# A change to a kernel

A Trainium2 kernel in raw Bass. Each change is traced through the code before it is run; then its result is given, and at the end why.

## The inputs

From the reference program:

~~~python
D_MODEL = 1024
BATCH = 1
SEQ = 512
DEPTH = 2
D_MIX = D_MODEL
D_CONV = D_MIX // 4
D_LRU = D_MIX // 4
D_ATTN = D_MIX // 2
CONV_KERNEL = 31
LRU_HEADS = 4
LRU_HEAD_DIM = D_LRU // LRU_HEADS
LRU_CONV = 4
LRU_C = 8.0
HEAD_DIM = 64
N_Q_HEADS = D_ATTN // HEAD_DIM
N_KV_HEADS = 2
GQA_REP = N_Q_HEADS // N_KV_HEADS
KV_DIM = N_KV_HEADS * HEAD_DIM
WINDOW = 128
BLOCK = 128
REL_BUCKETS = 32
REL_MAX_DIST = 128
D_FF = 2816
ALPHA = (2.0 * DEPTH) ** 0.25
BETA = (8.0 * DEPTH) ** -0.25
LN_EPS = 1e-5
D_IN = 2 * D_CONV + 2 * D_LRU + D_ATTN + 2 * KV_DIM
DEPTH_2 = 1
CTX_LEN = 256
GRID_W = 64
CHUNK = 128
ROWS_PER_CHUNK = CHUNK // GRID_W
EPS = 1e-6
SSD_HEAD_DIM = 64
SSD_HEADS = D_MODEL // SSD_HEAD_DIM
SSD_WIDTH = SSD_HEADS * SSD_HEAD_DIM
SSD_GROUPS = 4
SSD_STATE = 128
SSD_CONV = 3
DT_MIN = 0.001
DT_MAX = 0.1
GN = SSD_GROUPS * SSD_STATE
N_XBC = SSD_WIDTH + 2 * GN
N_SCAN = N_XBC + 2 * SSD_HEADS
MLP_WIDTH = D_MODEL
MLP_GROUP_DIM = 128
N_EXPERTS = 16
def setup_inputs(seed=0):
    out = dict(first_inputs(seed))
    for name, value in second_inputs(seed + 1).items():
        if name != "x":
            out[name + "_2"] = value
    return out
def setup_inputs(seed=0):
    import zlib
    import numpy as np
    out = dict(_drawn_inputs(seed))
    spreads = {}
    factors = {'lru_bx': 8.0, 'attn_sinks': 6.59, 'c_ctx_2': 2.76, 'd_skip_2': 8.0}
    for name, (base, spread) in spreads.items():
        noise = np.random.default_rng([zlib.crc32(name.encode()), seed]).standard_normal(out[name].shape)
        drawn = base * np.exp(spread * noise) if base else spread * noise
        out[name] = __import__('jax').numpy.asarray(drawn.astype(out[name].dtype))
    for name, factor in factors.items():
        out[name] = (out[name] * factor).astype(out[name].dtype)
    return out
~~~

## The kernel

This version passes the check below. Parts that the changes do not touch are left out, as marked.

~~~python
import concourse.bass as bass
from concourse import mybir
from contextlib import ExitStack
import numpy as np
def first_block_program(nc, d, mem):
    f32 = mybir.dt.float32
    ALU, ACT, AX = mybir.AluOpType, mybir.ActivationFunctionType, mybir.AxisListType
    ALPHA = (2.0 * 2) ** 0.25
    L, KT, FT, T = 2, 8, 22, 512
    HEADS, WIN = 8, 128
    SLOTS, HT, HK = 4, T // 2, FT // 2
    ctx = ExitStack()
    with ctx:
        arena, psum, scratch = mem["arena"], mem["psum"], mem["scratch"]
# ... lines 15 to 25 left out
        def sem(name):
            return mem["sem"](name)
# ... lines 28 to 33 left out
        ring = [place(2048) for _ in range(SLOTS)]
        wsum_at = cursor[0]
# ... lines 36 to 78 left out
        x_tok = yT.rearrange("p a b -> p (a b)").rearrange("p (t n) -> p t n", n=KT * 128)
# ... lines 80 to 87 left out
        x_sum = r_flat.rearrange("p (c k h t) -> p c k h t", c=2, k=4, h=2)
# ... lines 89 to 108 left out
        T1, B11, T3, B21, B22, T2, T4 = range(7)
# ... lines 110 to 128 left out
        s1, s2 = s12[:, 0, :, :], s12[:, 1, :, :]
# ... lines 130 to 153 left out
        bank_free = [sem("bank_free0"), sem("bank_free1")]
        set_free = [sem("set_free0"), sem("set_free1")]
        unit_done, x_ready, silu_done = sem("unit_done"), sem("x_ready"), sem("silu_done")
# ... lines 157 to 171 left out
        out_sums, y_sums, out_first, out_free, out_res = map(
            sem, ("out_sums", "y_sums", "out_first", "out_free", "out_res"))
# ... lines 174 to 226 left out
            def tiles(w):
                return w.rearrange("(k p) c -> p k c", p=128)
# ... lines 229 to 412 left out
        def _(pe):
# ... lines 414 to 677 left out
            def ffn(f):
# ... lines 679 to 688 left out
                for u in range(DOWN):
# ... lines 690 to 698 left out
                    wv, sv = w_blocks(g % SLOTS, n), w_sums(side_of(f, u), n)
# ... lines 700 to 790 left out
            def mixer(l):
# ... lines 792 to 802 left out
                def unit(n, j0=0, j1=KT):
                    side, g = n % 2, mix_at(l) + n
                    if j0 == 0:
                        pe.wait_ge(w_ready[g % SLOTS], landed(g))
                        if n in (4, 5):
                            pe.wait_ge(bank_free[side], l * BF + 1)
                        elif n >= 6:
                            pe.wait_ge(bank_free[side], l * BF + n // 2)
                        if n == 13:
                            pe.wait_ge(s_used, l * 4 + 4)
                    w = ring[g % SLOTS][:, 0:KT * 128].rearrange("p (k c) -> p k c", c=128)
                    for j in range(j0, j1):
                        k = NORM_ORDER[j]
                        mm = pe.matmul(bank(mix_bank(l, n)), w[:, k, :], xT[:, k, :],
                                       start=(j == 0), stop=(j == KT - 1))
                    if j1 == KT:
                        mm.then_inc(unit_done, 1)
                def out_product(p, x):
                    b0, slot = pair_set(p), pair_at(l, p) % SLOTS
                    wv, sv = o_blocks(slot), w_sums((p + 1) % 2, 4)
                    lo, hi = yT[:, 0:4, :], yT[:, 4:8, :]
                    b, c, w, right = {
# ... lines 825 to 938 left out
        def _(act):
# ... lines 940 to 1026 left out
            def ffn(f):
# ... lines 1028 to 1034 left out
                def silu(i):
# ... lines 1036 to 1040 left out
                    both = snaps[:, gate:gate + 2, 0:T]
# ... lines 1042 to 1178 left out
        def _(dve):
            def x_sums(k, ready):
                dve.wait_ge(x_ready, ready)
                lo, hi = xT[:, k, :].rearrange("p (h t) -> p h t", h=2), xT[:, k + 4, :]
# ... lines 1183 to 1234 left out
            def half_norm(n):
# ... lines 1236 to 1268 left out
                def minus_delta(h, k):
                    dve.wait_ge(h_delta, n * 4 + 2 * h + 2)
                    both = rT[:, k:k + 5:4, half(h)]
# ... lines 1272 to 1345 left out
            def sums(side, slot, n, loaded, done, wv=None, ready=sums_ready):
# ... lines 1347 to 1349 left out
                wv, sv = w_blocks(slot, n) if wv is None else wv, w_sums(side, n)
                a11, a12, a21, a22 = wv[:, 0, :, 0, :], wv[:, 1, :, 0, :], wv[:, 0, :, 1, :], wv[:, 1, :, 1, :]
# ... lines 1352 to 1415 left out
            def fine_sums(at, i, which):
                _, base = raw_of(at, i)
                first, step = (base, ada_slot_at + 512 - base) if which == 0 else (base + 2048, 512)
                def of(f2, d2):
                    at = first + f2 * 1024 + d2 * 256
                    return arena[:, at:at + 2 * step].rearrange("p (m s) -> p m s", s=step)[:, :, 0:256]
                a11, a12, a21, a22 = of(0, 0), of(0, 1), of(1, 0), of(1, 1)
                more = w_extra[:, 2 * which:2 * which + 2, :, :]
# ... lines 1424 to 1429 left out
            def unfold(f, i):
# ... lines 1431 to 1443 left out
                both = snaps[:, gate:gate + 2, 0:T]
# ... lines 1445 to 1453 left out
            def ffn(f):
                at = ffn_at(f)
                def hid_sums(part):
                    k0, n = PARTS[part]
                    def of(b, count=1, step=1):
                        return hid[:, b:b + (count - 1) * step + 1:step, k0:k0 + n, :]
# ... lines 1460 to 1577 left out
            def mixer(l):
# ... lines 1579 to 1623 left out
                def pair_sums(p, done):
# ... lines 1625 to 1702 left out
def second_mixer_program(nc, d, mem):
# ... lines 1704 to 1706 left out
    NT, NC, CH = 4, 2, 128
    H, G = 16, 4
    XS, BM, CM = 0, 8, 12
    ZC, UC, VC, GA, GB = 2080, 3104, 4128, 5152, 6176
    ctx = ExitStack()
    with ctx:
        arena, psum = mem["arena"], mem["psum"]
# ... lines 1714 to 1724 left out
        def sem(name):
            return mem["sem"]("m_" + name)
# ... lines 1727 to 1730 left out
        ring = [place(2048) for _ in range(2)]
# ... lines 1732 to 1736 left out
        wsum_at = cursor[0]
# ... lines 1738 to 1747 left out
        xm = place(KT, T)
# ... lines 1749 to 1753 left out
        x_tok = place(NT, 1024)
# ... lines 1755 to 1760 left out
        state = [place(NT, 1024) for _ in range(2)]
        scan_at = cursor[0]
        df, db, cf, cb = (place(2, 4, CH) for _ in range(4))
        before = arena[:, scan_at:scan_at + 4096]
# ... lines 1765 to 1767 left out
        sq_l = x_tok.rearrange("p a b -> p (a b)").rearrange("p (a b) -> p a b", b=T)
        v_tok = arena[:, b_tok_at:b_tok_at + NT * 1024].rearrange("p (a b) -> p a b", b=1024)
        uT = res
        sgu = state[1].rearrange("p a b -> p (a b)").rearrange("p (a b) -> p a b", b=T)
        sq_y = xbc[:, 0:8, :]
        x_flat = x_tok.rearrange("p a b -> p (a b)")
        merged = x_flat.rearrange("p (a b) -> p a b", b=T)
# ... lines 1775 to 1781 stand in the diff
        def z_at(n):
            return z_early[:, n, :] if n < 4 else z_s[:, n % 2, :]
# ... lines 1784 to 1787 left out
        HT = T // 2
        wsum = [arena[:, wsum_at + 1536 * i:wsum_at + 1536 * (i + 1)].rearrange("p (s k c) -> p s k c", s=3, c=128)
                for i in range(2)]
        blocks = [arena[:, scan_at + 1280 * i:scan_at + 1280 * (i + 1)].rearrange("p (b t) -> p b t", t=HT)
                  for i in range(4)]
# ... lines 1793 to 1799 stand in the diff
        T1, B11, T3, B21, B22, T2, T4 = range(7)
        PN1, PCB, PSN, PCW = 64, 80, 96, 112
# ... lines 1802 to 1805 left out
        names = ("ctx_in small_in wdt_in mean_ok ones_ok pads_ok consts ctx_tr ctx_t a_exp "
                 "unit_done sqc_ready varc_done zero_ok stdc_ready nc_ready xmc_ready sql_act sql_dve varl_done "
                 "stdl_ready rootl_ok spreadl rootc_ok spreadc nl_ready xml_ready dt_part_done dt_part_ok dt_mm dt_abs dt_exp dt_ok cum_done ac_ready w_ready2 tr_done "
# ... lines 1809 to 1821 stand in the diff
        assert wsum_at + 5120 <= xm_at
        joint_in = [sem("joint_in0"), sem("joint_in1"), sem("joint_in2")]
        lat_in = [sem("lat_in0"), sem("lat_in1"), sem("lat_in2")]
        lat_slots = [y[:, 0:4, :].rearrange("p a b -> p (a b)")] + ring
        second = state[1].rearrange("p a b -> p (a b)")
        lat_ws = [second[:, 1536 * i:1536 * (i + 1)].rearrange("p (s k c) -> p s k c", s=3, c=128) for i in range(2)]
        lat_t = [state[0][:, i, :].rearrange("p (k t) -> p k t", t=HT) for i in (1, 2, 3)]
        lat_t1, lat_t3, lat_t2 = lat_t
        lat_t4 = arena[:, scan_at + 3072:scan_at + 4096].rearrange("p (k t) -> p k t", t=HT)
# ... lines 1831 to 1833 left out
        def lat_a(j):
            return psum[:, 4 * (j % 2), 0:HT]
# ... lines 1836 to 1841 stand in the diff
        mem["expert_slots"] = [arena[:, at:at + 2048].rearrange("p (r c) -> p r c", r=2) for two in dead for at in two]
        mem["expert_in"] = [nc.alloc_semaphore(f"expert_in{i}") for i in range(len(mem["expert_slots"]))]
# ... lines 1844 to 1848 left out
        def _(sp):
            def slot_free(pair, side):
                sp.wait_ge(unit_done, 2 * pair + side + 1)
            def tiles(w):
                return w.rearrange("(k p) c -> p k c", p=128)
            def load(side, cols, sources):
                if len(sources) == 1:
                    to = ring[side][:, 0:KT * cols].rearrange("p (k c) -> p k c", c=cols)
                    for h in range(2):
                        sp.dma_start(to[:, 4 * h:4 * h + 4, :], tiles(sources[0](512 * h, 512)))\
                          .then_inc(w_ready[side], 16)
                else:
                    to = ring[side].rearrange("p (k c) -> p k c", c=cols)
                    for h in range(2):
                        sp.dma_start(to[:, KT * h:KT * h + KT, :], tiles(sources[h](0, 1024)))\
                          .then_inc(w_ready[side], 16)
            def of(name, c0, i, step, width):
                return lambda r, n: d[name][0, r:r + n, bass.ds(i * step + c0, width)]
            def single(pair0, n, c0, name="w_in_2"):
                with sp.Fori(0, n) as i:
                    for side in range(2):
                        slot_free(i + pair0, side)
                        load(side, 128, [of(name, c0 + side * 128, i, 256, 128)])
            single(LAT0, 1, 0)
            sp.dma_start(c_tok, d["ctx_2"][0].rearrange("(t p) n -> p t n", p=128)).then_inc(s["ctx_in"], 16)
            sp.dma_start(w_dt, tiles(d["w_in_2"][0, :, 2048:2080])).then_inc(s["wdt_in"], 16)
# ... lines 1875 to 1881 left out
            def lat_load(j):
                to = lat_blocks(j).rearrange("p d k f c -> p d k (f c)")
                for half in range(2):
                    src = d["w_in_2"][0, 512 * half:512 * half + 512, 512 + 256 * j:768 + 256 * j]
                    sp.dma_start(to[:, half, :, :], tiles(src)).then_inc(lat_in[j % 3], 16)
            single(CTX, 3, 0)
            sp.wait_ge(s["nc_ready"], KT)
            lat_load(0)
            single(CTX + 3, 3, 768)
            for side in range(2):
                slot_free(UA, side)
                lat_load(1 + side)
            for j in range(3, LP):
                sp.wait_ge(s["lat_done"], 7 * (j - 2))
# ... lines 1896 to 1898 left out
            for side in range(2):
                sp.wait_ge(s["lat_done"], 7 * (LP - 1 + side))
                load(side, 128, [of("w_in_2", UC + side * 128, 0, 0, 128)])
            single(UA + 1, 1, UC + 256)
# ... lines 1903 to 1910 stand in the diff
            sp.dma_start(bs_bc, d["b_s_2"][0].rearrange("g i -> (g i)").partition_broadcast(128))\
              .then_inc(s["ln_in"], 16)
            def joint_load(u, name, c0):
                if u:
                    sp.wait_ge(unit_done, JOINT + u)
                else:
                    sp.wait_ge(s["xbc_ready"], 12 + 16)
                    sp.wait_ge(s["z_ok"], 4)
                to = w_blocks(u).rearrange("p d k f c -> p d k (f c)")
                for half in range(2):
# ... lines 1921 to 1927 stand in the diff
            sp.wait_ge(s["mix_used"], 8)
            sp.wait_ge(s["res_out"], 16)
# ... lines 1930 to 1983 left out
        def _(pe):
            pe.sem_inc(unit_done, 2)
            pe.sem_inc(bank_free[0], 1)
            pe.sem_inc(bank_free[1], 1)
            def wait_unit(pair, side):
                pe.wait_ge(w_ready[side], pair * 32 + 32)
                pe.wait_ge(bank_free[side], pair + 1)
# ... lines 1991 to 2024 left out
            def lat_pair(j):
                wv, sv = lat_blocks(j), lat_ws[j % 2]
                def product(out, w, right, start):
                    for k in range(4):
                        mm = pe.matmul(out, w[:, k, :], right[:, k, :], start=(start and k == 0), stop=(k == 3),
                                       skip_group_check=True)
                    mm.then_inc(s["lat_done"], 1)
                pe.wait_ge(s["lat_sums"], j + 1)
                if j >= 2:
                    pe.wait_ge(s["lat_snap"], 5 * (j - 1))
                product(lat_a(j), wv[:, 0, :, 0, :], xm[:, 0:4, 0:HT], True)
                if j:
                    pe.wait_ge(s["lat_comb"], 3 * j)
                product(lat_b, sv[:, 0, :, :], lat_t1, True)
                pe.wait_ge(s["lat_snap"], 5 * j + 1)
# ... lines 2040 to 2043 left out
                pe.wait_ge(s["lat_snap"], 5 * j + 3)
# ... lines 2045 to 2066 left out
            def unit(m, x, ready=None):
                side = m % 2
                wait_unit(m // 2, side)
                for k in range(KT):
                    if ready is not None:
                        pe.wait_ge(ready, k + 1)
                    mm = pe.matmul(bank(side), ring[side][:, k * 128:(k + 1) * 128], x[:, k, :],
                                   start=(k == 0), stop=(k == KT - 1))
                mm.then_inc(unit_done, 1)
# ... lines 2076 to 2122 left out
            pe.wait_ge(bank_free[0], LAT1 + 1)
            pe.wait_ge(bank_free[1], LAT1 + 1)
            pe.wait_ge(s["lat_x"], 1)
# ... lines 2126 to 2134 left out
            pe.wait_ge(s["lat_snap"], 5 * (LP - 1))
            unit(UA * 2, xm)
            pe.wait_ge(s["lat_comb"], 3 * LP)
# ... lines 2138 to 2140 left out
            pe.wait_ge(bank_free[0], VP + 1)
            pe.wait_ge(bank_free[1], VP + 1)
# ... lines 2143 to 2157 left out
            def outputs(n):
# ... lines 2159 to 2161 left out
                for h in range(4):
# ... lines 2163 to 2165 left out
                    pe.matmul(out, state[0][:, c, cols], cf[:, b, h, :], start=False, stop=False)
                    mm = pe.matmul(out, state[1][:, c, cols], cb[:, b, h, :], start=False, stop=True)
                mm.then_inc(s["y_done"], 1)
            def v_half(j):
                n, half = j // 2, j % 2
                pair, side = VP + n // 2, n % 2
                wait_unit(pair, side)
                if n and half == 0:
                    pe.wait_ge(s["vh_free"], n)
                if n and half:
                    before = VP * 2 + n - 1
                    pe.wait_ge(bank_free[before % 2], before // 2 + 2)
                w = ring[side].rearrange("p (k c) -> p k c", c=256)
                for t in range(2):
                    tile = 2 * half + t
                    for k in range(KT):
                        mm = pe.matmul(psum[:, half, t * 256:(t + 1) * 256],
# ... lines 2183 to 2199 stand in the diff
            pe.wait_ge(s["ws_in_s"], 16)
            for r in range(2):
                for q in range(4):
# ... lines 2203 to 2214 left out
            def group_var(q):
                if q >= 2:
                    pe.wait_ge(s["gstd"], q - 1)
                for t in range(2):
# ... lines 2219 to 2234 stand in the diff
            pe.wait_ge(bank_free[0], MERGE + 1)
            pe.wait_ge(bank_free[1], MERGE + 1)
            def joint_unit(u, x, x_sum):
                m = u % 2
                wv, sv, b0 = w_blocks(u), wsum[m], 4 * m
                for k in range(4):
                    if u == 2:
                        pe.wait_ge(s["y_sums"], k + 1)
                    if u == 16:
# ... lines 2244 to 2252 stand in the diff
                                        (2, HT, wv[:, 0, k, 1, :], T3)):
                        mm = pe.matmul(psum[:, b0 + b, c:c + HT], w, right[xb], start=(k == 0 and c == 0),
                                       stop=(k == 3), skip_group_check=True)
                mm.then_inc(unit_done, 1)
# ... lines 2257 to 2263 stand in the diff
                else:
# ... lines 2265 to 2274 stand in the diff
        def _(act):
            def add_shift(dst, which, n_ready, out_ready):
# ... lines 2277 to 2280 left out
            def unit_copies(pair, pad, width):
                for side in range(2):
                    act.wait_ge(unit_done, pair * 2 + side + 3)
                    act.copy(pad[:, side, 1:1 + width], psum[:, side, 0:width]).then_inc(bank_free[side], 1)
            def unit_silus(pair, width, dst, tile):
                for side in range(2):
                    act.wait_ge(s["conv_done"], pair * 2 + side + 1)
                    act.activation(dst[:, tile + side, :], cv[:, side, 0:width], ACT.Silu,
# ... lines 2289 to 2301 left out
            def token_copies(n, round0):
                for r in range(3 * n):
                    act.wait_ge(s["tr_done"], round0 + r + 1)
                    c, part = r // 3, r % 3
                    to = x_tok[:, c, part * 512:(part + 1) * 512] if part < 2 else b_tok[:, c, :]
                    act.copy(to, bank(6 + r % 2)).then_inc(s["tr_used"], 1)
# ... lines 2308 to 2332 left out
            def lat_silu(j, side):
                act.wait_ge(s["conv_done"], (LAT1 + j) * 2 + side + 1)
                act.activation(xbc[:, 4 + 2 * j + side, :], cv[:, side, :], ACT.Silu,
                               bias=par(PCB + 4 + 2 * j + side)).then_inc(s["xbc_ready"], 1)
            def lat_copies(j):
                def copy(product, to, of):
                    act.wait_ge(s["lat_done"], 7 * j + product)
                    act.copy(to, of).then_inc(s["lat_snap"], 1)
                if j:
                    act.wait_ge(s["conv_done"], (LAT1 + j - 1) * 2 + 1)
# ... lines 2343 to 2359 left out
            def u_out(m, k):
                act.wait_ge(unit_done, m + 3)
                act.activation(uT[:, k, :], bank(m % 2), ACT.Gelu_apprx_tanh).then_inc(bank_free[m % 2], 1)
            for k in range(4):
                u_out(UA * 2 + k, k)
            def decay_matrices(n):
                c, g, b = n // G, n % G, n % 2
                act.wait_ge(s["tm_ready"], n + 1)
                if n >= 2:
                    act.wait_ge(s["y_done"], n - 1)
# ... lines 2370 to 2372 left out
                for way, m, ready in ((1, db, "fb_ready"), (0, df, "ff_ready")):
                    for h in range(4):
                        at = H * way + 4 * g + h
# ... lines 2376 to 2383 stand in the diff
            def square_y(n):
                act.wait_ge(s["z_ok"], n + 1)
                act.activation(sq_y[:, n, :], y[:, n, :], ACT.Square).then_inc(s["y_sq"], 1)
            decay_matrices(0)
            for n in range(NT * G):
                if n < 8:
                    at, half = n // 2, n % 2
                    if half:
                        act.wait_ge(unit_done, VP * 2 + at + 3)
                    else:
                        act.wait_ge(s["vh_done"], at + 1)
# ... lines 2395 to 2404 stand in the diff
                        act.activation(sq_v, v_tok[:, t, :], ACT.Square, accum_out=v_var[:, t:t + 1])
                        act.drain()
                if n == 8:
                    act.drain()
# ... lines 2409 to 2414 stand in the diff
            last.then_inc(s["ws_ok"], 1)
            act.activation(v_var, v_var, ACT.Sqrt, scale=1.0 / 1024, bias=eps6).then_inc(s["v_std"], 1)
# ... lines 2417 to 2422 left out
            silu_z(4)
            silu_z(5)
# ... lines 2425 to 2428 left out
            silu_z(6)
            silu_z(7)
# ... lines 2431 to 2434 left out
            for u in range(20):
                act.wait_ge(unit_done, JOINT + u + 3)
                act.copy(blocks[u % 4][:, 4, :], psum[:, 4 * (u % 2), 0:HT]).then_inc(s["first_ok"], 1)
                if u < 16 and u % 4 < 2:
                    act.wait_ge(s["collected0" if u % 2 == 0 else "collected1"], u // 2 + 1)
                    act.activation(blocks[u % 4][:, 0:4, :], blocks[u % 4][:, 0:4, :], ACT.Sigmoid)\
                       .then_inc(s["sig_ok"], 1)
        @block.vector
        def _(dve):
# ... lines 2444 to 2464 left out
            def scan_units(pair0, n, pad, width, tile0=0):
                for i in range(n):
                    for side in range(2):
                        dve.wait_ge(bank_free[side], i + pair0 + 2)
# ... lines 2469 to 2542 left out
            def lat_sums_of_x():
                lo, hi = xm[:, 0:4, :], xm[:, 4:8, :]
# ... lines 2545 to 2551 left out
                dve.tensor_tensor(lat_t4, hi[:, :, 0:HT], lat_t2, ALU.subtract).then_inc(s["lat_x"], 1)
            def lat_sums(j):
                dve.wait_ge(lat_in[j % 3], 32 * (j // 3) + 32)
                if j >= 2:
                    dve.wait_ge(s["lat_done"], 7 * (j - 1))
                wv, sv = lat_blocks(j), lat_ws[j % 2]
                a11, a12, a21, a22 = wv[:, 0, :, 0, :], wv[:, 1, :, 0, :], wv[:, 0, :, 1, :], wv[:, 1, :, 1, :]
# ... lines 2559 to 2563 left out
                dve.tensor_tensor(sv[:, 2, :, :], a12, sv[:, 1, :, :], ALU.subtract).then_inc(s["lat_sums"], 1)
            def lat_combine(j):
                for product, snap, to, more in ((4, 1, lat_pad(0, 0), lat_c), (5, 4, lat_pad(1, 1), lat_p5[j % 2]),
                                                (6, 4, lat_pad(0, 1), lat_b)):
                    dve.wait_ge(s["lat_done"], 7 * j + product)
                    dve.wait_ge(s["lat_snap"], 5 * j + snap)
                    dve.tensor_tensor(to, to, more, ALU.add).then_inc(s["lat_comb"], 1)
                dve.drain()
            def lat_conv(j):
                for side in range(2):
                    dve.wait_ge(s["xbc_ready"], 4 + 2 * LP + 2 * (j - 1) + side + 1)
                    if side:
                        dve.wait_ge(s["lat_snap"], 5 * j + 5)
# ... lines 2577 to 2642 left out
            def masked(n):
                b = n % 2
                dve.wait_ge(s["bc_done"], n + 1)
                if n >= 2:
                    dve.wait_ge(s["y_done"], n - 1)
# ... lines 2648 to 2663 left out
            def skip(n):
                c, g, b = n // G, n % G, n % 2
                chunk = slice(c * CH, (c + 1) * CH)
                dve.wait_ge(s["y_done"], n + 1)
                for t in range(2):
                    k = 2 * g + t
                    last = dve.scalar_tensor_tensor(out=y[:, k, chunk], in0=xbc[:, k, chunk],
                                                    scalar=d_skip[:, k:k + 1],
                                                    in1=psum[:, 4 + 3 * b, 256 + t * CH:256 + (t + 1) * CH],
# ... lines 2673 to 2680 stand in the diff
                    skip(n - 1)
# ... lines 2682 to 2687 stand in the diff
                    dve.tensor_reduce(v_sum[:, t:t + 2], v_tok[:, t:t + 2, :], AX.X, ALU.add)
                    dve.drain()
                    dve.tensor_scalar(v_sum[:, t:t + 2], v_sum[:, t:t + 2], 1.0 / 1024, None, ALU.mult)
# ... lines 2691 to 2697 left out
            skip(NT * G - 1)
            def gate_u(g):
# ... lines 2700 to 2704 left out
                dve.tensor_tensor(sgu[:, g, :], mixed[:, g % 2, :], uT[:, g, :], ALU.mult).then_inc(s["mix_used"], 1)
# ... lines 2706 to 2714 left out
            def right_sums(x, x_sum, k, ready):
                lo, hi = x[:, k, :].rearrange("p (h t) -> p h t", h=2), x[:, k + 4, :]
                dve.tensor_tensor(x_sum[:, 0, k, :, :], x[:, k:k + 5:4, HT:], lo, ALU.subtract)
                dve.drain()
                dve.tensor_tensor(x_sum[:, 1, k, 0, :], hi[:, HT:], x_sum[:, 0, k, 0, :], ALU.subtract)
                dve.drain()
                dve.tensor_tensor(x_sum[:, 1, k, 1, :], hi[:, 0:HT], x_sum[:, 1, k, 0, :], ALU.subtract)\
                   .then_inc(s[ready], 1)
            def weight_sums(u):
# ... lines 2724 to 2727 left out
                wv, sv = w_blocks(u), wsum[side]
                a11, a12, a21, a22 = wv[:, 0, :, 0, :], wv[:, 1, :, 0, :], wv[:, 0, :, 1, :], wv[:, 1, :, 1, :]
# ... lines 2730 to 2734 left out
                dve.tensor_tensor(sv[:, 2, :, :], a12, sv[:, 1, :, :], ALU.subtract).then_inc(s["sums_ok"], 1)
            def collect(u):
                m, out = u % 2, blocks[u % 4]
                ps = psum[:, 4 * m:4 * m + 4, :].rearrange("p b (h t) -> p (b h) t", h=2)
                dve.wait_ge(s["first_ok"], u + 1)
# ... lines 2740 to 2746 left out
                dve.tensor_tensor(out[:, 2:4, :], out[:, 3:4, :].to_broadcast([128, 2, HT]), ps[:, 3:5, :],
                                  ALU.add).then_inc(s["collected0" if m == 0 else "collected1"], 1)
# ... lines 2749 to 2756 left out
                                         in1=ln_w, op0=ALU.mult, op1=ALU.mult)
            dve.drain()
            dve.tensor_tensor(v_tok, v_tok, ln_b.unsqueeze(1).to_broadcast([128, NT, 1024]), ALU.add)\
# ... lines 2760 to 2767 stand in the diff
            gate_u(2)
# ... lines 2769 to 2776 stand in the diff
            weight_sums(0)
            gate_u(6)
            gate_u(7)
# ... lines 2780 to 2782 left out
            for k in range(2):
                right_sums(y, y_sum, k, "y_sums")
            norm_y(3)
            for u in range(20):
                collect(u)
                if u == 0:
                    weight_sums(2)
                    for k in range(2, 4):
                        right_sums(y, y_sum, k, "y_sums")
                    for k in range(4):
                        right_sums(sgu, sgu_sum, k, "sgu_sums")
# ... lines 2794 to 2803 left out
                elif u % 4 >= 2:
# ... lines 2805 to 2807 left out
                    dve.wait_ge(s["sig_ok"], 2 * j + u % 4 - 1)
# ... lines 2809 to 2820 left out
def experts_program(nc, d, mem):
    f32 = mybir.dt.float32
    ALU, ACT, AX = mybir.AluOpType, mybir.ActivationFunctionType, mybir.AxisListType
    KT, T, NT, E, CAP, D = 8, 512, 4, 16, 64, 1024
    PAIRS, SLOTS, UNITS = E // 2, 18, 24
    ctx = ExitStack()
    with ctx:
        arena, psum = mem["arena"], mem["psum"]
# ... lines 2829 to 2875 left out
        ring = mem["expert_slots"] + [two_rows(at + 2 * D * i) for at in late for i in range(2)]
# ... lines 2877 to 2888 left out
        s = {n: mem["sem"]("e_" + n) for n in (
# ... lines 2890 to 2894 left out
        w_ready = mem["expert_in"] + [mem["sem"](f"e_w_ready{i}") for i in range(len(mem["expert_in"]), SLOTS)]
# ... lines 2896 to 2901 left out
        def _(sp):
# ... lines 2903 to 2906 left out
            def load(n):
                q, u = n // UNITS, n % UNITS
                name, j, e = ("w_gate_2", "w_up_2", "w_down_2")[u // KT], u % KT // 2, u % 2
                src = d[name][0, 2 * q + e, j * 256:(j + 1) * 256, :]
                sp.dma_start(ring[n % SLOTS], src.rearrange("(p r) c -> p r c", r=2)).then_inc(w_ready[n % SLOTS], 16)
# ... lines 2912 to 3103 left out
        def _(act):
# ... lines 3105 to 3113 left out
            def rows_out(rounds):
                for r in rounds:
                    act.wait_ge(s["tok_tr"], r + 1)
                    to = res_tok[:, r // 2, :] if r < 2 * NT else gate_row
# ... lines 3118 to 3314 left out
def build(nc, d):
    f32 = mybir.dt.float32
    size = 53000
    scratch = nc.dram_tensor("band_scratch", (8, 128, 384), f32, kind="Internal").ap()
    d["res_scratch"] = nc.dram_tensor("residual_scratch", (128, 8, 512), f32, kind="Internal").ap()
    with ExitStack() as ctx:
        mem = {"arena": ctx.enter_context(nc.sbuf_tensor("arena", [128, size], f32)),
               "psum": ctx.enter_context(nc.psum_tensor("psum", [128, 8, 512], f32)),
               "scratch": scratch, "size": size}
        for program in (first_block_program, second_mixer_program, experts_program):
            sems = []
            def sem(name):
                sems.append(nc.alloc_semaphore(name))
                return sems[-1]
            mem["sem"] = sem
# ... lines 3330 to 3346 left out
~~~

## The check

Each version is built for the chip and then run in the instruction-level simulator with its race detector on. The run must end, and the outputs must be finite and agree with the reference within bounds. A version can fail by a data race, a semaphore race, a deadlock, NaN or inf, wrong values, a read of memory that it has not written, or a refusal by the build. The simulator fills memory that was never written with NaN and refuses most reads of bytes that still belong to an earlier tile.

## Change 1, to the kernel above

~~~diff
--- before.py
+++ after.py
@@ -1775,7 +1775,7 @@
         tail = xbc[:, 8:16, :].rearrange("p a b -> p (a b)")
         ln_w, ln_b, bs_bc = tail[:, 0:1024], tail[:, 1024:2048], tail[:, 2048:3072]
         ws_T = tail[:, 3072:4096].rearrange("p (g i) -> p g i", g=8)
-        sq_v = x_flat[:, 1024:2048]
+        sq_v = x_flat[:, 2048:3072]
         mixed = x_flat[:, 2048:3072].rearrange("p (s t) -> p s t", s=2)
         z_s = df.rearrange("p s h i -> p s (h i)")
         z_early = arena[:, wsum_at + 3072:wsum_at + 5120].rearrange("p (s t) -> p s t", t=T)
@@ -1793,7 +1793,11 @@
         assert wsum_at + 3072 <= scan_at and scan_at + 5120 <= mem["size"]
         def four_sums(flat):
             return flat.rearrange("p (c k h t) -> p c k h t", c=2, k=4, h=2)
-        xm_sum = four_sums(state[0].rearrange("p a b -> p (a b)"))
+        def tile_sums(flat):
+            return flat.rearrange("p (k t) -> p k t", t=HT)
+        pair_t1, pair_t4 = tile_sums(state[0][:, 0, :]), tile_sums(state[0][:, 1, :])
+        pair_t2, pair_t3 = tile_sums(state[1][:, 0, :]), tile_sums(x_tok[:, 0, :])
+        xm_t2, xm_t3 = tile_sums(state[0][:, 2, :]), tile_sums(state[0][:, 3, :])
         y_sum = four_sums(arena[:, b_tok_at:b_tok_at + 4096])
         sgu_sum = four_sums(tail)
         merged_sum = four_sums(xbc_flat[:, 0:4096])
@@ -1809,13 +1813,13 @@
                  "tr_used xw_ready st_done st_used  conv_done xbc_ready bc_done tm_ready "
                  "ea_ready fb_ready ff_ready cc_ready pb_ready m_ready y_done y_used ln_in ws_in_s "
                  "vh_done vh_free res_out res_back v_gelu v_mean v_sq v_std v_ok ws_tr ws_ok u_ok mix_done mix_used y_sq gvar_done gstd y_ok "
-                 "z_ok sums_ok lat_x lat_sums lat_done lat_snap lat_comb xm_sums y_sums sgu_sums merged_sums first_ok collected0 collected1 sig_ok").split()
+                 "z_ok sums_ok xm_moved pair_x pair_sums pair_done pair_snap pair_comb pair_act lat_x lat_sums lat_done lat_snap lat_comb y_sums sgu_sums merged_sums first_ok collected0 collected1 sig_ok").split()
         s = {n: sem(n) for n in names}
         w_ready = [sem("w_ready0"), sem("w_ready1")]
         bank_free = [sem("bank_free0"), sem("bank_free1")]
         unit_done = s["unit_done"]
-        LAT0, CTX, LAT1, UA, VP, UB, ZP, MERGE = 0, 2, 8, 8, 10, 12, 14, 18
-        LP = 6
+        LAT0, CTX, LAT1, UA, VP, ZP, MERGE = 0, 2, 8, 8, 10, 12, 14
+        LP, SP = 6, 4
         JOINT = 2 * MERGE
         KINDS = (("w_in_2", GA), ("w_in_2", GB), ("w_pa_2", 0), ("w_pb_2", 0))
         slots = ring + [arena[:, wsum_at + 3072:wsum_at + 5120]]
@@ -1836,6 +1840,22 @@
         lat_b, lat_c = psum[:, 1, 0:HT], psum[:, 5, 0:HT]
         def lat_pad(side, h):
             return pad_l[:, side, 1 + h * HT:1 + (h + 1) * HT]
+        pair_in = [sem("pair_in0"), sem("pair_in1")]
+        early_room = arena[:, wsum_at + 3072:wsum_at + 5120]
+        def pair_blocks(p):
+            return ring[p % 2].rearrange("p (d k f c) -> p d k f c", d=2, k=4, f=2)
+        def pair_ws(p):
+            if p == 0:
+                rooms = [early_room[:, 512 * i:512 * i + 512] for i in range(3)]
+            else:
+                rooms = [x_tok[:, 1, 0:512], x_tok[:, 1, 512:1024], state[1][:, 1, 0:512]]
+            return [v.rearrange("p (k c) -> p k c", c=128) for v in rooms]
+        def pair_p5(p):
+            return early_room[:, 1536:1536 + HT] if p == 0 else state[1][:, 1, 512:512 + HT]
+        def pair_to(p, side, h):
+            row = uT[:, 4 + 2 * p + side, :] if p < 2 else z_early[:, 2 * p - 4 + side, :]
+            return row[:, h * HT:(h + 1) * HT]
+        pair_a, pair_b, pair_c = psum[:, 0, 0:HT], psum[:, 1, 0:HT], psum[:, 1, HT:]
         dead = ((xm_at, xm_at + 2048), (xm_at + 24576, xm_at + 26624), (xm_at + 4096, xm_at + 6144),
                 (xm_at + 20480, xm_at + 22528), (xm_at + 12288, xm_at + 14336), (xm_at + 28672, xm_at + 30720))
         mem["slots_from"] = xm_at
@@ -1903,8 +1923,19 @@
             for n in range(4):
                 slot_free(VP + n // 2, n % 2)
                 load(n % 2, 256, [of("w_in_2", VC + 256 * n, 0, 0, 256)])
-            single(UB, 2, UC + 512)
-            single(ZP, 3, ZC)
+            for p in range(SP):
+                if p < 2:
+                    slot_free(VP + 1, p)
+                else:
+                    sp.wait_ge(s["pair_done"], 7 * (p - 1))
+                to = pair_blocks(p).rearrange("p d k f c -> p d k (f c)")
+                c0 = (UC + 512, UC + 768, ZC, ZC + 256)[p]
+                for half in range(2):
+                    sp.dma_start(to[:, half, :, :], tiles(d["w_in_2"][0, 512 * half:512 * half + 512, c0:c0 + 256]))\
+                      .then_inc(pair_in[p % 2], 16)
+            for side in range(2):
+                sp.wait_ge(s["pair_done"], 7 * (SP - 1 + side))
+                load(side, 128, [of("w_in_2", ZC + 512 + side * 128, 0, 0, 128)])
             sp.wait_ge(s["y_used"], 16)
             for to, name in ((ln_w, "sgu_ln_w_2"), (ln_b, "sgu_ln_b_2")):
                 sp.dma_start(to, d[name][0].partition_broadcast(128)).then_inc(s["ln_in"], 16)
@@ -1921,7 +1952,7 @@
                     sp.dma_start(to[:, half, :, :], tiles(d[name][0, 512 * half:512 * half + 512, c0:c0 + 256]))\
                       .then_inc(joint_in[(u + 2) % 3], 16)
             joint_load(0, "w_in_2", GA)
-            single(ZP + 3, 1, ZC + 768)
+            single(ZP + 1, 1, ZC + 768)
             for u in range(1, 16):
                 name, c0 = KINDS[u % 4]
                 joint_load(u, name, c0 + u // 4 * 256)
@@ -2183,17 +2214,42 @@
                                        xm[:, k, tile * 128:(tile + 1) * 128], w[:, k, :],
                                        start=(k == 0), stop=(k == KT - 1))
                 mm.then_inc(unit_done if half else s["vh_done"], 1)
+            def pair_product(out, w, right, start):
+                for k in range(4):
+                    mm = pe.matmul(out, w[:, k, :], right[:, k, :], start=(start and k == 0), stop=(k == 3),
+                                   skip_group_check=True)
+                mm.then_inc(s["pair_done"], 1)
+            def pair_half(p, half):
+                wv, (s1, s2, s4) = pair_blocks(p), pair_ws(p)
+                if half == 0:
+                    if p == 0:
+                        pe.wait_ge(s["vh_free"], 4)
+                        pe.wait_ge(bank_free[1], ZP + 1)
+                        pe.wait_ge(s["pair_x"], 3)
+                    pe.wait_ge(s["pair_sums"], p + 1)
+                    if p:
+                        pe.wait_ge(s["pair_comb"], 3 * p)
+                    pair_product(pair_b, s1, pair_t1, True)
+                    if p:
+                        pe.wait_ge(s["pair_snap"], 5 * p)
+                    pair_product(pair_a, wv[:, 0, :, 0, :], xm[:, 0:4, 0:HT], True)
+                    pair_product(pair_c, wv[:, 1, :, 0, :], xm[:, 4:8, 0:HT], False)
+                    pe.wait_ge(s["pair_snap"], 5 * p + 2)
+                    pair_product(pair_a, s2, pair_t2, False)
+                else:
+                    pe.wait_ge(s["pair_snap"], 5 * p + 3)
+                    pair_product(pair_a, wv[:, 0, :, 1, :], pair_t3, False)
+                    pair_product(pair_b, s4, xm[:, 4:8, HT:], False)
+                    pe.wait_ge(s["pair_snap"], 5 * p + 4)
+                    if p == 0:
+                        pe.wait_ge(s["pair_x"], 4)
+                    pair_product(pair_a, wv[:, 1, :, 1, :], pair_t4, False)
             bcasts(0)
             for n in range(NT * G):
                 if n < 8:
                     v_half(n)
-                elif n < 12:
-                    if n == 8:
-                        pe.wait_ge(s["vh_free"], 4)
-                        pe.wait_ge(bank_free[1], UB + 1)
-                    unit(UB * 2 + n - 8, xm)
                 else:
-                    unit(ZP * 2 + n - 12, xm)
+                    pair_half((n - 8) // 2, n % 2)
                 if n + 1 < NT * G:
                     bcasts(n + 1)
                 outputs(n)
@@ -2219,16 +2275,18 @@
                     pe.wait_ge(s["y_sq"], 2 * q + t + 1)
                     mm = pe.matmul(bank(6 + q % 2), ones256, sq_y[:, 2 * q + t, :], start=(t == 0), stop=(t == 1))
                 mm.then_inc(s["gvar_done"], 1)
-            unit(ZP * 2 + 4, xm)
-            unit(ZP * 2 + 5, xm)
+            pe.wait_ge(s["pair_snap"], 5 * SP)
+            unit(ZP * 2, xm)
+            pe.wait_ge(s["pair_comb"], 3 * SP)
+            unit(ZP * 2 + 1, xm)
             group_var(0)
             group_var(1)
             mix(0)
             mix(1)
-            unit(ZP * 2 + 6, xm)
+            unit(ZP * 2 + 2, xm)
             mix(2)
             mix(3)
-            unit(ZP * 2 + 7, xm)
+            unit(ZP * 2 + 3, xm)
             group_var(2)
             for g in range(4, 8):
                 mix(g)
@@ -2244,9 +2302,9 @@
                         pe.wait_ge(s["merged_sums"], k + 1)
                     if u == 0 and k == 2:
                         group_var(3)
+                    t1, t2, t3, t4 = x_sum
                     right = {B11: x[:, k, 0:HT], B21: x[:, k + 4, 0:HT], B22: x[:, k + 4, HT:],
-                             T1: x_sum[:, 0, k, 0, :], T3: x_sum[:, 0, k, 1, :],
-                             T2: x_sum[:, 1, k, 0, :], T4: x_sum[:, 1, k, 1, :]}
+                             T1: t1[:, k, :], T2: t2[:, k, :], T3: t3[:, k, :], T4: t4[:, k, :]}
                     for b, c, w, xb in ((0, 0, wv[:, 0, k, 0, :], B11), (0, HT, wv[:, 1, k, 0, :], B21),
                                         (3, 0, sv[:, 2, k, :], B22), (1, 0, sv[:, 1, k, :], T2),
                                         (1, HT, wv[:, 1, k, 1, :], T4), (2, 0, sv[:, 0, k, :], T1),
@@ -2257,7 +2315,7 @@
             for u in range(20):
                 pe.wait_ge(s["sums_ok"], u + 1)
                 if u == 0:
-                    pe.wait_ge(s["xm_sums"], 4)
+                    pe.wait_ge(s["xm_moved"], 2)
                 elif u == 1:
                     pe.wait_ge(s["mix_used"], 8)
                     pe.wait_ge(s["gstd"], 4)
@@ -2265,10 +2323,13 @@
                     pe.wait_ge(s["collected0" if u % 2 == 0 else "collected1"], u // 2)
                 if u == 3:
                     pe.wait_ge(s["sgu_sums"], 4)
+                def parts(x_sum):
+                    return [x_sum[:, c, :, h, :] for c, h in ((0, 0), (1, 0), (0, 1), (1, 1))]
+                xm_sum = (pair_t1, xm_t2, xm_t3, pair_t4)
                 if u >= 16:
-                    joint_unit(u, merged, merged_sum)
+                    joint_unit(u, merged, parts(merged_sum))
                 else:
-                    joint_unit(u, *((xm, xm_sum), (xm, xm_sum), (y, y_sum), (sgu, sgu_sum))[u % 4])
+                    joint_unit(u, *((xm, xm_sum), (xm, xm_sum), (y, parts(y_sum)), (sgu, parts(sgu_sum)))[u % 4])
             pe.wait_ge(s["collected0"], 10)
             keep_clock(0, 5)
         @block.scalar
@@ -2376,8 +2437,24 @@
                         last = act.activation(m[:, b, h, :], m[:, b, h, :], ACT.Exp,
                                               bias=nacum[:, c, at:at + 1])
                     last.then_inc(s[ready], 1)
+            def pair_copies(p, half):
+                def copy(product, to, of):
+                    act.wait_ge(s["pair_done"], 7 * p + product)
+                    act.copy(to, of).then_inc(s["pair_snap"], 1)
+                if half == 0:
+                    copy(1, pair_p5(p), pair_b)
+                    copy(2, pair_to(p, 0, 0), pair_a)
+                    copy(4, pair_to(p, 0, 1), pair_a)
+                else:
+                    copy(5, pair_to(p, 1, 1), pair_a)
+                    copy(7, pair_to(p, 1, 0), pair_a)
+            def pair_activation(p):
+                act.wait_ge(s["pair_comb"], 3 * p + 3)
+                act.drain()
+                both = uT[:, 4 + 2 * p:6 + 2 * p, :] if p < 2 else z_early[:, 2 * p - 4:2 * p - 2, :]
+                act.activation(both, both, ACT.Gelu_apprx_tanh if p < 2 else ACT.Silu).then_inc(s["pair_act"], 1)
             def silu_z(n):
-                act.wait_ge(unit_done, ZP * 2 + n + 3)
+                act.wait_ge(unit_done, ZP * 2 + n - 4 + 3)
                 if n >= 6:
                     act.wait_ge(s["z_ok"], n - 1)
                 act.activation(z_at(n), bank(n % 2), ACT.Silu).then_inc(bank_free[n % 2], 1)
@@ -2395,10 +2472,8 @@
                     act.activation(v_tok[:, 2 * half:2 * half + 2, at * 256:(at + 1) * 256],
                                    bank(half).rearrange("p (t c) -> p t c", c=256), ACT.Gelu_apprx_tanh)\
                        .then_inc(bank_free[at % 2] if half else s["vh_free"], 1)
-                elif n < 12:
-                    u_out(UB * 2 + n - 8, n - 4)
                 else:
-                    silu_z(n - 12)
+                    pair_copies((n - 8) // 2, n % 2)
                 if n >= 14:
                     act.wait_ge(s["v_mean"], 1)
                     for t in (2 * n - 28, 2 * n - 27):
@@ -2409,6 +2484,11 @@
                     act.sem_inc(s["v_gelu"], 1)
                 if n + 1 < NT * G:
                     decay_matrices(n + 1)
+                if n in (9, 11, 13, 15):
+                    pair_activation((n - 8) // 2)
+            act.wait_ge(s["y_done"], NT * G)
+            act.copy(xm_t2, pair_t2).then_inc(s["xm_moved"], 1)
+            act.copy(xm_t3, pair_t3).then_inc(s["xm_moved"], 1)
             act.wait_ge(s["ws_tr"], 1)
             for r in range(2):
                 last = act.copy(ws_T[:, 4 * r:4 * r + 4, :].rearrange("p a b -> p (a b)"), bank(2 + r))
@@ -2673,8 +2753,30 @@
                                                     op0=ALU.mult, op1=ALU.add)
                 last.then_inc(s["y_used"], 1)
             def gate_y(n):
-                dve.wait_ge(bank_free[n % 2], ZP + n // 2 + 2)
+                if n < 4:
+                    dve.wait_ge(s["pair_act"], 3 + n // 2)
+                else:
+                    dve.wait_ge(bank_free[n % 2], ZP + (n - 4) // 2 + 2)
                 dve.tensor_tensor(y[:, n, :], y[:, n, :], z_at(n), ALU.mult).then_inc(s["z_ok"], 1)
+            def pair_weight_sums(p):
+                dve.wait_ge(pair_in[p % 2], 32 * (p // 2) + 32)
+                if p >= 2:
+                    dve.wait_ge(s["pair_done"], 7 * (p - 1) + 6)
+                wv, (s1, s2, s4) = pair_blocks(p), pair_ws(p)
+                a11, a12, a21, a22 = wv[:, 0, :, 0, :], wv[:, 1, :, 0, :], wv[:, 0, :, 1, :], wv[:, 1, :, 1, :]
+                dve.tensor_tensor(s1, a21, a22, ALU.add)
+                dve.tensor_tensor(a21, a11, a21, ALU.subtract)
+                dve.drain()
+                dve.tensor_tensor(s2, s1, a11, ALU.subtract)
+                dve.drain()
+                dve.tensor_tensor(s4, a12, s2, ALU.subtract).then_inc(s["pair_sums"], 1)
+            def pair_combine(p, half):
+                for product, snap, to, more in (((3, 2, pair_to(p, 0, 0), pair_c),),
+                                                ((5, 4, pair_to(p, 1, 1), pair_p5(p)),
+                                                 (6, 4, pair_to(p, 0, 1), pair_b)))[half]:
+                    dve.wait_ge(s["pair_done"], 7 * p + product)
+                    dve.wait_ge(s["pair_snap"], 5 * p + snap)
+                    dve.tensor_tensor(to, to, more, ALU.add).then_inc(s["pair_comb"], 1)
             masked(0)
             for n in range(NT * G):
                 if n:
@@ -2682,6 +2784,20 @@
                 combine(n)
                 if n + 1 < NT * G:
                     masked(n + 1)
+                lo, hi = xm[:, 0:4, :], xm[:, 4:8, :]
+                if n == 5:
+                    dve.tensor_tensor(pair_t1, lo[:, :, HT:], lo[:, :, 0:HT], ALU.subtract).then_inc(s["pair_x"], 1)
+                    dve.tensor_tensor(pair_t3, hi[:, :, HT:], lo[:, :, HT:], ALU.subtract).then_inc(s["pair_x"], 1)
+                    dve.drain()
+                if n == 6:
+                    dve.tensor_tensor(pair_t2, hi[:, :, HT:], pair_t1, ALU.subtract).then_inc(s["pair_x"], 1)
+                    pair_weight_sums(0)
+                if n == 8:
+                    dve.tensor_tensor(pair_t4, hi[:, :, 0:HT], pair_t2, ALU.subtract).then_inc(s["pair_x"], 1)
+                if n >= 8:
+                    pair_combine((n - 8) // 2, n % 2)
+                if n in (9, 11, 13):
+                    pair_weight_sums((n - 7) // 2)
                 if n in (10, 11):
                     t = 2 * n - 20
                     dve.wait_ge(s["v_gelu"], 1)
@@ -2760,8 +2876,7 @@
                .then_inc(s["v_ok"], 1)
             gate_y(4)
             gate_y(5)
-            for k in range(2):
-                right_sums(xm, xm_sum, k, "xm_sums")
+            dve.wait_ge(s["xm_moved"], 2)
             gate_u(0)
             gate_u(1)
             norm_y(0)
@@ -2769,8 +2884,6 @@
             gate_u(3)
             norm_y(1)
             gate_y(6)
-            for k in range(2, 4):
-                right_sums(xm, xm_sum, k, "xm_sums")
             gate_y(7)
             gate_u(4)
             gate_u(5)
~~~

### Trace

1. The hunks in order.
 - `sq_v` moves to `x_flat[:, 2048:3072]`.
 - `xm_sum` is replaced by `pair_t1..t4` in `state[0]`, `state[1]` and `x_tok[:, 0]`, with later copies `xm_t2` and `xm_t3`.
 - Semaphores `xm_moved` and `pair_*` are added and `xm_sums` goes. `UB` goes, `ZP` becomes 12, `MERGE` 14, and `SP` is 4.
 - Helpers place pair weights in `ring[p % 2]`, sums in `early_room` or `x_tok[:, 1]` and `state[1][:, 1]`, and products in PSUM banks 0 and 1.
 - The load queue replaces `single(UB, 2, ...)` and `single(ZP, 3, ...)` by four pair loads plus one two-sided load. A later `single` takes `ZP + 1`.
 - PE runs `pair_half` at n = 8..15, then `unit(ZP * 2 ..)`. `joint_unit` takes four separate sums.
 - ACT gets `pair_copies`, `pair_activation` and two moves.
 - DVE gets the operand sums, `pair_weight_sums` and `pair_combine`. `gate_y` has new waits and two `right_sums(xm, ...)` blocks go.

2. Algebra of one pair. With b11, b12 the halves of `lo` and b21, b22 those of `hi`: t1 = b12-b11, t3 = b22-b12, t2 = b22-t1, t4 = b21-t2. Weights: s1 = a21+a22, `a21` becomes a11-a21, s2 = s1-a11, s4 = a12-s2. Output (0,0) is a11·b11 + a12·b21. Output (0,1) is a11·b11 + s2·t2, plus s1·t1 + s4·b22 in `pair_b`. Output (1,1) adds s3·t3 and the saved s1·t1. Output (1,0) adds a22·t4. These are the four right products, so the arithmetic holds.

3. Do the accumulation flags in bank 1 hold? Product 1 starts `pair_b` with `start` true. Product 3 writes `pair_c` at HT with `start=False`. The Trainium skill's PSUM page says the first matmul clears the whole bank's bits and a later one without the flag overwrites where the bit is clear. Columns HT: are therefore overwritten, and product 6 adds to `pair_b`. This closes.

4. Snap and comb counts. For p = 0, copies take done 1, 2, 4, 5, 7 and give snaps 1..5. PE waits snap 2 before product 4, 3 before product 5 and 4 before product 7. For p = 1, product 1 waits comb 3 and product 2 waits snap 5. For p = 3 the waits are comb 9 and snap 15. After the loop, snap 20 guards bank 0 and comb 12 guards bank 1. Data bytes are ordered.

5. Is bank 1 kept to one engine at a time? ACT's `copy(1, pair_p5(p), pair_b)` needs only done 7p+1. PE goes on to product 3, `pair_product(pair_c, ..., False)`, in the same bank with no wait for snap 5p+1; the snap 5p+2 wait stands after it. The ACT read and the PE write of bank 1 can overlap in different columns. Likewise DVE's read of `pair_c` (comb 3p+1) is not awaited by name before product 6 writes `pair_b`. The same PSUM page calls same bank and quadrant from two engines a collision even at disjoint columns. This stays as a possible conflict.

6. Storage life. `pair_t1` and `pair_t3` are written at n = 5 after `skip(4)` waited `y_done` 5, so chunk 0 of the states and `x_tok` is finished. `pair_ws(1)` is written at n = 9 after `y_done` 9, and chunk 1 ended at n = 7. `pair_ws(2)` reuses the p = 1 rooms after done 13, the product that last reads s4. `sq_v` writes chunk 2 at n = 14, after ACT waited `y_done` 13, past n = 11. What held `early_room` before n = 6 is in left-out lines.

7. Unit numbering for the weight ring. `pe.sem_inc(unit_done, 2)` starts the count at 2, so unit m finished means `unit_done` >= m + 3. `slot_free(pair, side)` waits 2·pair + side + 1, which for m = 2·pair + side is m + 1: unit m - 2, the slot's previous occupant, is done. So `slot_free(P, side)` licenses the load of pair P itself.

8. The V loads by hand, with VP = 10.
 - n = 0 and n = 1 wait 21 and 22 and fill ring 0 and 1 for units 20 and 21.
 - n = 2: `slot_free(11, 0)` waits 23, unit 20 done, and fills ring 0 for unit 22.
 - n = 3: `slot_free(11, 1)` waits 24, unit 21 done, and fills ring 1 for unit 23.

9. Next on the same queue: `if p < 2: slot_free(VP + 1, p)`. For p = 0 that is `slot_free(11, 0)`, again 23. For p = 1 it is `slot_free(11, 1)`, again 24. The removed `single(UB, 2, ...)` began at pair 12 with waits 25 and 26, that is, units 22 and 23 done. Does any other wait stand before the DMA? The lines after `slot_free` form `to` and `c0` and start the DMA into `pair_blocks(p)`, which is `ring[p % 2]`. There is none.

10. Is 23 enough by some other path? At 23 PE has finished V column block 0 only. Block 2, `v_half(4)` and `v_half(5)`, reads `ring[0]` at n = 4 and 5 of the scan loop, after `wait_unit(11, 0)`. SP has just issued unit 22's load, and passing 24 for unit 23's load needs only block 1, finished at `v_half(3)`. So at `unit_done` = 24 the pair 0 DMA is issued into `ring[0]` while PE is about to start `v_half(4)`. Pair 1's DMA into `ring[1]` follows at once, in front of `v_half(6)` and `v_half(7)`.

11. Could DMA order save it? The DMA page says two DMAs through one queue are not ordered in their writes, so unit 23's V load and pair 1's load into `ring[1]` are unordered as well: they are issued with no completion wait between them. PE's wait on `w_ready` covers only the V load and says nothing of the later overwrite.

12. The comparable earlier handover is `slot_free(UA, side)` before `lat_load(1 + side)`: UA = 8 waits 17 and 18, units 14 and 15 done, the last users of CTX + 5 = 7. That matches the rule of step 7 and shows 11 is one pair short, for both sides.

13. Remaining waits. For p >= 2 the load waits done 7 or 14, the previous pair's last product in that slot. The two-sided load waits done 21 and 28. `w_ready` for pair 12 is then the next 32 on each side, since the pairs count on `pair_in`. `silu_z(4)` waits 24 + 3 = 27, unit 24. `gate_y(4)` waits `bank_free[0]` 14. No cycle appears; DVE's wait for `pair_in[0]` at n = 6 is met.

14. Weighing. The early reload of both ring slots is unordered against PE's reads of V weights on every schedule, and its DMAs also overlap the V loads. Wrong values in V would follow too, but the race detector meets the unordered access first. The bank 1 overlap of step 5 is of the same class and comes later. The forecast is a data race on `ring`.

Verdict before the run: it fails with a data race (chance of passing: 3 in 100).

### Result

The version failed with a data race.

~~~text
RaceCondition: Single-core race (core 0)
WRITE(arena) without proper synchronization with prior op WRITE(arena) that updates m_w_ready0 to 368, but this WRITE only waited on m_w_ready0 >= 352 since its last clear or decrement (8 increments before that are not counted). Both are SDMA packets (numbered per (queue, engine) ring, over the whole run, in the order their producers registered them): prior is packets on HWDGE queue of SP (qSPDynamicHW) engines 0,1,2,3,4,5,6,7,8,9,10,11,12,13,14,15 (#583 on engine 0); current is packets on HWDGE queue of SP (qSPDynamicHW) engines 0,1,2,3,4,5,6,7,8,9,10,11,12,13,14,15 (#587 on engine 0): same r [cut]
Prior Instruction I-12603 :  SP DMACopy wait:S[m_unit_done]>=23 out=[dt.float32@arena_set+4482:[[53000, 128], [256, 4], [1, 256]]] in=[dt.float32@in_w_in_2_dram_set+4640:[[7200, 128], [921600, 4], [1, 256]]] queue=qSPDynamicHW mode=Copy oob_is_err=True cce_op=AluOpType.bypass single_packet=False ant_dge_precooked=True  update:S[m_w_ready0]+=16
Current Instruction I-12609 :  SP DMACopy wait:S[m_unit_done]>=23 out=[dt.float32@arena_set+4482:[[53000, 128], [256, 4], [1, 256]]] in=[dt.float32@in_w_in_2_dram_set+3616:[[7200, 128], [921600, 4], [1, 256]]] queue=qSPDynamicHW mode=Copy oob_is_err=True cce_op=AluOpType.bypass single_packet=False ant_dge_precooked=True  update:S[m_pair_in0]+=16
~~~

## Trying a fix

Steps 7 to 10 found it: both messages' instructions waited `m_unit_done` >= 23. The prior write, first half of unit 22's V load, raises `m_w_ready0` to 11·32 + 16 = 368; the current one feeds `m_pair_in0`. The repair needs pair 12's waits, 25 and 26. Step 5's bank 1 overlaps also need waits.

~~~diff
--- before.py
+++ after.py
@@ -1926,5 +1926,5 @@
             for p in range(SP):
                 if p < 2:
-                    slot_free(VP + 1, p)
+                    slot_free(ZP, p)
                 else:
                     sp.wait_ge(s["pair_done"], 7 * (p - 1))
@@ -2234,4 +2234,5 @@
                         pe.wait_ge(s["pair_snap"], 5 * p)
                     pair_product(pair_a, wv[:, 0, :, 0, :], xm[:, 0:4, 0:HT], True)
+                    pe.wait_ge(s["pair_snap"], 5 * p + 1)
                     pair_product(pair_c, wv[:, 1, :, 0, :], xm[:, 4:8, 0:HT], False)
                     pe.wait_ge(s["pair_snap"], 5 * p + 2)
@@ -2240,4 +2241,5 @@
                     pe.wait_ge(s["pair_snap"], 5 * p + 3)
                     pair_product(pair_a, wv[:, 0, :, 1, :], pair_t3, False)
+                    pe.wait_ge(s["pair_comb"], 3 * p + 1)
                     pair_product(pair_b, s4, xm[:, 4:8, HT:], False)
                     pe.wait_ge(s["pair_snap"], 5 * p + 4)
~~~

At 25 and 26 units 22 and 23 have finished, and each had waited for its whole V load, so both slots are free of reads and writes. The new PE waits close no cycle: ACT's first copy needs only product 1, and DVE's first combine of a pair needs only work before PE's next half. The main risk is a hidden life in left-out lines, above all of `early_room` at n = 6, or a wait in `gate_u`. Chance of passing: 77 in 100.

The patched version passed the check.

The run confirms that 25 and 26 order the pair loads after the V loads and their reads, and that the two added waits close no cycle; the patched version was not run on a chip. It cures the fault and keeps the whole change, giving up the loads' early start and the bank 1 overlaps of product 3 with ACT's copy and of product 6 with DVE's read. Neither bank 1 hunk was tested alone. The result prints one message, and the two instructions that waited `m_unit_done` >= 23 are its prior and its current one.

## Why change 1 failed

The rule is that of step 7: a load may overwrite a ring slot once the slot's last unit has finished, since that unit's own wait on `w_ready` covers the landing of its weights. Before the change, `single(UB, 2, ...)` supplied this order.

A chip would be harmed: the Trainium skill's DMA page gives two DMAs on one queue no order between their writes. V weights or pair weights could be mixed or replaced early.

The trace in hindsight. The forecast was right. Steps 8 to 10 decided it. Step 10 stressed PE's reads of `ring[0]`; step 11 gave the write against write that the message names, spelled out for `ring[1]`, while the message shows it on `ring[0]`. Step 6 left the earlier contents of `early_room` to left-out lines; the patched version keeps that room, and the check raised no objection there. Step 5's bank 1 doubt was not run in isolation, but the patched version adds a wait at each of its two places, before product 3 and before product 6.

To carry over. When a load loop that reuses a ring is replaced by another, recompute each slot-free wait from the slot's last occupant; a value already used to license that occupant's load proves neither its landing nor its reads.
